# A change to a kernel

A Trainium2 kernel in raw Bass. Each change is traced through the code before it is run; then its result is given, and at the end why.

## The inputs

From the reference program:

~~~python
D_MODEL = 1024
BATCH = 1
SEQ = 512
DEPTH = 2
D_MIX = D_MODEL
D_LRU = D_MIX // 2
H_LRU = 8
LRU_BLK = D_LRU // H_LRU
CONV_W = 4
LRU_C = 8.0
D_NSA = D_MIX - D_LRU
HEAD_DIM = 64
N_HEADS = D_NSA // HEAD_DIM
N_KV = 2
GROUP = N_HEADS // N_KV
KV_W = N_KV * HEAD_DIM
CMP_LEN = 32
CMP_STRIDE = 16
CMP_HID = 256
SLC_BLK = 64
SLC_TOPK = 16
WINDOW = 512
WIN_QBLK = 128
SLC_QBLK = 64
ROPE_THETA = 10000.0
EPS = 1e-6
NEG = -1e30
FORCE_BONUS = 1e4
SCALE = HEAD_DIM ** -0.5
D_IN = 2 * D_LRU + 2 * D_NSA + 6 * KV_W + 3 * N_HEADS
kernel_name = 'hymba_griffin_nsa_hybrid'
F32 = jnp.float32
_drawn_inputs = setup_inputs
def setup_inputs(seed: int = 0) -> dict:
    key = jax.random.key(seed)
    ks = jax.random.split(key, 20)
    nrm = lambda k, shape, scale: jax.random.normal(k, shape, dtype=F32) * scale
    u = jax.random.uniform(ks[7], (DEPTH, D_LRU), dtype=F32, minval=0.9, maxval=0.999)
    a0 = u ** (1.0 / LRU_C)
    return {
        'x': nrm(ks[0], (BATCH, SEQ, D_MODEL), 1.0),
        'norm_g': 1.0 + nrm(ks[1], (DEPTH, D_MODEL), 0.02),
        'w_in': nrm(ks[2], (DEPTH, D_MODEL, D_IN), D_MODEL ** -0.5),
        'conv_w': nrm(ks[3], (DEPTH, CONV_W, D_LRU), CONV_W ** -0.5),
        'conv_b': nrm(ks[4], (DEPTH, D_LRU), 0.02),
        'lru_wa': nrm(ks[5], (DEPTH, H_LRU, LRU_BLK, LRU_BLK), LRU_BLK ** -0.5),
        'lru_ba': nrm(ks[6], (DEPTH, D_LRU), 0.02),
        'lru_wi': nrm(ks[8], (DEPTH, H_LRU, LRU_BLK, LRU_BLK), LRU_BLK ** -0.5),
        'lru_bi': nrm(ks[9], (DEPTH, D_LRU), 0.02),
        'lru_lambda': jnp.log(a0) - jnp.log1p(-a0),
        'cmp_pos_k': nrm(ks[10], (DEPTH, CMP_LEN, HEAD_DIM), 0.1),
        'cmp_pos_v': nrm(ks[11], (DEPTH, CMP_LEN, HEAD_DIM), 0.1),
        'cmp_k_w1': nrm(ks[12], (DEPTH, CMP_LEN * HEAD_DIM, CMP_HID), (CMP_LEN * HEAD_DIM) ** -0.5),
        'cmp_k_w2': nrm(ks[13], (DEPTH, CMP_HID, HEAD_DIM), CMP_HID ** -0.5),
        'cmp_v_w1': nrm(ks[14], (DEPTH, CMP_LEN * HEAD_DIM, CMP_HID), (CMP_LEN * HEAD_DIM) ** -0.5),
        'cmp_v_w2': nrm(ks[15], (DEPTH, CMP_HID, HEAD_DIM), CMP_HID ** -0.5),
        'w_out': nrm(ks[16], (DEPTH, D_MIX, D_MODEL), D_MIX ** -0.5),
        'final_g': 1.0 + nrm(ks[17], (D_MODEL,), 0.02),
    }
def setup_inputs(seed=0):
    import zlib
    import numpy as np
    out = dict(_drawn_inputs(seed))
    spreads = {}
    factors = {'norm_g': 4.944,
     'lru_ba': 8.0,
     'lru_bi': 8.0,
     'cmp_pos_k': 8.0,
     'cmp_pos_v': 3.366,
     'final_g': 2.875}
    for name, (base, spread) in spreads.items():
        noise = np.random.default_rng([zlib.crc32(name.encode()), seed]).standard_normal(out[name].shape)
        drawn = base * np.exp(spread * noise) if base else spread * noise
        out[name] = __import__('jax').numpy.asarray(drawn.astype(out[name].dtype))
    for name, factor in factors.items():
        out[name] = (out[name] * factor).astype(out[name].dtype)
    return out
~~~

## The kernel

This version passes the check below. Parts that the changes do not touch are left out, as marked.

~~~python
from contextlib import ExitStack
import numpy as np
import concourse.bass as bass
from concourse import mybir
F32, F32R, BF16 = mybir.dt.float32, mybir.dt.float32r, mybir.dt.bfloat16
ALU, ACT, AX = mybir.AluOpType, mybir.ActivationFunctionType, mybir.AxisListType
P = 128
D_MODEL, SEQ, DEPTH = 1024, 512, 2
D_LRU = D_NSA = 512
LRU_BLK, CONV_W = 64, 4
HD, N_KV, GROUP = 64, 2, 4
CMP_LEN, CMP_STRIDE, CMP_HID = 32, 16, 256
EPS, BIG = 1e-6, 1e30
KT = D_MODEL // P
TT = SEQ // P
CT = D_LRU // P
NC = SEQ // CMP_STRIDE - CMP_LEN // CMP_STRIDE + 1
NPAIR = CMP_LEN // 2
NCOL = N_KV * NC + 1
HT = CMP_HID // P
COL_U, COL_GL, COL_Q, COL_GN = 0, 512, 1024, 1536
COL_KC, COL_VC, COL_KS, COL_VS, COL_KW, COL_VW, COL_GATE = 2048, 2176, 2304, 2432, 2560, 2688, 2816
N_GATE = 24
PG, PFG, PCW, PCB, PBA, PBI, PLAM, NPAR = 0, 16, 24, 56, 64, 72, 80, 88
N_STAGE, N_RING, N_PT, N_E = 3, 2, 4, 3
FILL = {0: ("gn1",), 1: ("gn2",), 2: ("gn3",)}
def schedule():
    s = []
    for l in range(DEPTH):
        def z(*names):
            s.extend(("Z", l, name) for name in names)
        def c1(kv, *parts):
            s.extend(("C1", l, kv, part) for part in parts)
        z("gl0", "gl1", "kc")
        s.append(("FLAT", l, 0))
        z("vc")
        c1(0, 0, 1)
        z("u0")
        c1(0, 2, 3)
        s.append(("SILU", l, 0))
        z("u1")
        s.extend([("HID", l, 0), ("FLAT", l, 1), ("GATES", l, 0)])
        z("gl2")
        c1(1, 0, 1)
        s.append(("GATES", l, 1))
        z("gl3")
        c1(1, 2, 3)
        s.append(("SILU", l, 1))
        z("ks")
        s.extend([("HID", l, 1), ("LRU", l, 0)])
        z("u2")
        s.append(("ROPE", l, "ks"))
        z("kw")
        s.extend([("LOW", l, "ks"), ("GATES", l, 2)])
        z("u3")
        s.append(("ROPE", l, "kw"))
        z("q0")
        s.extend([("LOW", l, "kw"), ("GATES", l, 3)])
        z("vs")
        s.append(("LRU", l, 1))
        s.append(("ROPE", l, "q0"))
        z("q1")
        s.extend([("LOW", l, "q0"), ("TURN", l, "vs")])
        z("vw")
        s.append(("ROPE", l, "q1"))
        z("q2")
        s.extend([("LOW", l, "q1"), ("TURN", l, "vw")])
        z("gate")
        s.append(("ROPE", l, "q2"))
        z("q3")
        s.extend([("LOW", l, "q2"), ("TURN", l, "gate")])
        z("gn0")
        s.extend([("ROPE", l, "q3"), ("LOW", l, "q3")])
        n = 0
        for i in reversed(range(TT)):
            for b in range(2):
                for pair in range(2):
                    s.append(("UNIT", l, (i, b, pair), FILL.get(n, ())))
                    n += 1
                    if n == 3:
                        s.append(("CSOFT", l))
        s.append(("UNIT", l, None, ()))
        s += [("OUT", l, m) for m in range(KT)]
        s.append(("NORM", l))
    s.append(("FINAL",))
    return s
def stem(name):
    return name.rstrip("0123")
class Plan:
    def __init__(self, sched):
        self.split = []
        self.z = [(("X", m), "dve") for m in range(KT)]
        self.aux = [("params", "dve"), ("pos", "dve"), (("ss", -1), "dve"), (("rb", -1), "act")]
        self.e = []
        last = None
        for st in sched:
            k = st[0]
            if k in ("Z", "OUT"):
                self.chunk(st)
                if k == "Z" and stem(st[2]) != "u":
                    self.e.append(st[1:])
            elif k == "GATES":
                self.z += [((*st, "a"), "act"), ((*st, "i"), "act")]
            elif k == "C1" and st[3] == 3:
                self.aux.append((("C1", st[1], st[2]), "dve"))
            elif k == "HID":
                self.aux.append((st, "dve"))
            elif k == "TURN":
                self.aux.append((st, "act"))
            elif k == "ROPE" and stem(st[2]) == "q":
                self.aux.append((st, "dve"))
            elif k == "UNIT":
                for name in st[3]:
                    self.chunk(("Z", st[1], name))
                    self.e.append((st[1], name))
                if last and last[1:] == (1, 1):
                    self.e.append((st[1], f"y{last[0]}"))
                last = st[2]
            elif k == "NORM":
                self.aux += [(("ss", st[1]), "dve"), (("rb", st[1]), "act")]
            elif k == "FINAL":
                self.z += [(("F", m), "tok") for m in range(KT)]
        self.loads, n = self.split[:N_RING], N_RING
        for st in sched:
            if st[0] == "C1":
                self.loads.append(st)
            steps = self.steps_ahead(st)
            self.loads += self.split[n:n + steps]
            n += steps
        self.split_no = {key: n for n, key in enumerate(self.split)}
        self.load_no = {key: n for n, key in enumerate(self.loads)}
        self.z_no = {key: n for n, (key, _) in enumerate(self.z)}
        self.aux_no = {key: n for n, (key, _) in enumerate(self.aux)}
        self.e_no = {key: n for n, key in enumerate(self.e)}
        self.rope = [st[1:] for st in sched if st[0] == "ROPE"]
        self.rope_no = {key: n for n, key in enumerate(self.rope)}
        self.units = [(st[1], *st[2]) for st in sched if st[0] == "UNIT" and st[2]]
        self.unit_no = {key: n for n, key in enumerate(self.units)}
        self.turns, self.first_turn = 0, {}
        for key in self.units:
            self.first_turn[key] = self.turns
            self.turns += self.turns_of(key)
        self.silus, self.ropes, n_silu, n_rope = {}, {}, 0, 0
        for st in sched:
            names = st[2:] if st[0] == "Z" else st[3] if st[0] == "UNIT" else ()
            for name in names:
                if stem(name) in ("gl", "gn"):
                    self.silus[(st[1], name)], self.ropes[(st[1], name)] = n_silu, n_rope
                    n_silu += 1
            if st[0] == "ROPE":
                self.silus[st], self.ropes[st] = n_silu, n_rope
                n_rope += 1
        self.staged_at, count = {}, [0] * N_STAGE
        for n, key in enumerate(self.loads):
            count[n % N_STAGE] += 16 * self.pieces(key)
            self.staged_at[key] = count[n % N_STAGE]
    def chunk(self, st):
        self.split.append(st)
        self.z.append((st, "out" if st[0] == "OUT" else "dve"))
    @staticmethod
    def steps_ahead(st):
        return 1 if st[0] in ("Z", "OUT") else len(st[3]) if st[0] == "UNIT" else 0
    @staticmethod
    def turns_of(key):
        _, i, b, _ = key
        return i + 1 + (b == 1)
    @staticmethod
    def unit_order(turns):
        order = [("S", 0), ("S", 1), ("S", 2)]
        for k in range(turns + 1):
            if k < turns:
                order.append(("T", k))
            if k == 0:
                order.append(("S", 3))
            if 1 <= k <= turns:
                order.append(("W", k - 1))
        return order
    @staticmethod
    def pieces(key):
        if key[0] == "OUT":
            return 3
        return 2 if key[0] == "Z" and stem(key[2]) in ("q", "gn", "gate") else 1
    def freed(self, uses, n):
        who = uses[n][1]
        return who, sum(w == who for _, w in uses[:n + 1])
def hybrid_trunk(nc, x, norm_g, w_in, conv_w, conv_b, lru_wa, lru_ba, lru_wi, lru_bi, lru_lambda,
                 cmp_pos_k, cmp_pos_v, cmp_k_w1, cmp_k_w2, cmp_v_w1, cmp_v_w2, w_out, final_g,
                 rope_cos, rope_sin, out):
    sched = schedule()
    plan = Plan(sched)
    split_no, load_no, z_no, aux_no, e_no = plan.split_no, plan.load_no, plan.z_no, plan.aux_no, plan.e_no
    rope_no, unit_no, first_turn = plan.rope_no, plan.unit_no, plan.first_turn
    ctx = ExitStack()
    with ctx:
        def sb(name, shape, dt=F32):
            return ctx.enter_context(nc.sbuf_tensor(name, shape, dt))
        def sem(name):
            return ctx.enter_context(nc.semaphore(name))
        def psum(name, n):
            return [ctx.enter_context(nc.psum_tensor(f"{name}{k}", [P, SEQ], F32)) for k in range(n)]
        xT = sb("xT", [P, KT, SEQ])
        h_hi, h_lo = sb("h_hi", [P, KT, SEQ], F32R), sb("h_lo", [P, KT, SEQ], F32R)
        y_hi, y_lo = sb("y_hi", [P, KT, SEQ], F32R), sb("y_lo", [P, KT, SEQ], F32R)
        stage = sb("stage", [P, N_STAGE, KT * P])
        w_hi, w_lo = sb("w_hi", [P, N_RING, KT * P], F32R), sb("w_lo", [P, N_RING, KT * P], F32R)
        probs = sb("probs", [P, 8, SEQ])
        probsT = sb("probsT", [P, N_PT, SEQ])
        q_st = sb("q_st", [P, 8, SEQ], F32R)
        k_st = sb("k_st", [P, 2, N_KV, 2, SEQ], F32R)
        v_sb = sb("v_sb", [P, 2, TT, P])
        silu_g = sb("silu_g", [P, 4, SEQ])
        cosT, sinT = sb("cosT", [P, SEQ]), sb("sinT", [P, SEQ])
        ident, ones = sb("ident", [P, P]), sb("ones", [P, P])
        ident_b, causal_b = sb("ident_b", [P, P], BF16), sb("causal_b", [P, P], BF16)
        E = sb("E", [P, N_E, SEQ])
        swp = sb("swp", [P, SEQ])
        rstd = sb("rstd", [P, SEQ])
        upad = sb("upad", [P, SEQ + CONV_W - 1])
        cmpb = sb("cmpb", [P, NPAIR * NCOL])
        bd = sb("bd", [P, CT, 2, P])
        w2 = sb("w2", [P, 2, HT, HD])
        par, posT = sb("par", [P, NPAR]), sb("posT", [P, 2, DEPTH, NPAIR])
        hb, hid = sb("hb", [P, HT, NCOL]), sb("hid", [P, HT, NCOL - 1])
        kc_bd, vc_sb = sb("kc_bd", [P, N_KV * NC]), sb("vc_sb", [NC, N_KV, HD])
        mask_c, row_ok = sb("mask_c", [P, TT, NC]), sb("row_ok", [P, TT])
        gates = sb("gates", [P, TT, N_GATE])
        mn, rs, coef = sb("mn", [P, 2, 4]), sb("rs", [P, 2, 4]), sb("coef", [P, 2, 4])
        mnc, rsc = sb("mnc", [P, TT, 8]), sb("rsc", [P, TT, 8])
        soft = sb("soft", [P, 5, 8])
        nsp, psp = sb("nsp", [P, 8]), sb("psp", [P, 8])
        hba, hbi = sb("hba", [P, 8]), sb("hbi", [P, 8])
        ms, mhalf, rt = sb("ms", [P, TT]), sb("mhalf", [P, TT]), sb("rt", [P, TT])
        par_row, pos_row = E[:, 0, 0:P], E[:, 0, P:2 * P]
        flat = cmpb[:, :].rearrange("p (j c) -> p j c", c=NCOL)
        sc = cmpb[:, 0:TT * 8 * NC].rearrange("p (i h c) -> p i h c", i=TT, c=NC)
        x_tok = probs[:, :, :].rearrange("p (t a) n -> p t (a n)", t=TT)
        sq_tmp, sq_acc = swp, upad[:, CONV_W - 1:]
        diag = probs[:, 0, :]
        UC, A = [probs[:, 0, :], probs[:, 1, :]], [probs[:, 2, :], probs[:, 3, :]]
        M, IU = [probs[:, 4, :], probs[:, 5, :]], [probs[:, 6, :], probs[:, 7, :]]
        THR, THI, TH, SQ = (probsT[:, n, :] for n in range(4))
        z_ps, s_ps, t_ps = psum("z_ps", 2), psum("s_ps", 2), psum("t_ps", 2)
        (o_ps,), (a_ps,) = psum("o_ps", 1), psum("a_ps", 1)
        s_ps.append(a_ps)
        x_in, par_in, tab_in, small_in = sem("x_in"), sem("par_in"), sem("tab_in"), sem("small_in")
        staged = [sem(f"staged{k}") for k in range(N_STAGE)]
        stored = sem("stored")
        hi_split, lo_pool, lo_dve, cmp_used = sem("hi_split"), sem("lo_pool"), sem("lo_dve"), sem("cmp_used")
        z_full, z_dve, z_act = sem("z_full"), sem("z_dve"), sem("z_act")
        a_full, a_dve, a_act = sem("a_full"), sem("a_dve"), sem("a_act")
        s_full, t_full = sem("s_full"), sem("t_full")
        dve_link, pool_link = sem("dve_link"), sem("pool_link")
        first_consts = sem("first_consts")
        consts, lam_ok, exp_lam, lru_par = sem("consts"), sem("lam_ok"), sem("exp_lam"), sem("lru_par")
        x_new, h_hi_ok, h_lo_ok = sem("x_new"), sem("h_hi_ok"), sem("h_lo_ok")
        squared, sq_added, root_ok, diag_ok = sem("squared"), sem("sq_added"), sem("root_ok"), sem("diag_ok")
        gate_tanh, silu_ok = sem("gate_tanh"), sem("silu_ok")
        conv_ok, a_ok, th_ok, sq_ok, m_ok, root_m = sem("conv_ok"), sem("a_ok"), sem("th_ok"), sem("sq_ok"), sem("m_ok"), sem("root_m")
        ylru_ok, ylru_hi, ylru_lo = sem("ylru_ok"), sem("ylru_hi"), sem("ylru_lo")
        flat_ok, hid_in, hid_tanh, hid_ok = sem("flat_ok"), sem("hid_in"), sem("hid_tanh"), sem("hid_ok")
        rot_ok, rope_hi, rope_lo = sem("rot_ok"), sem("rope_hi"), sem("rope_lo")
        cs_sub, cs_exp, cs_ok = sem("cs_sub"), sem("cs_exp"), sem("cs_ok")
        min_ok, exp_ok, p_ok, pt_act, pt_dve, pv_done = sem("min_ok"), sem("exp_ok"), sem("p_ok"), sem("pt_act"), sem("pt_dve"), sem("pv_done")
        ynsa_ok, ynsa_hi, ynsa_lo = sem("ynsa_ok"), sem("ynsa_hi"), sem("ynsa_lo")
        fin_ok, tok_ok = sem("fin_ok"), sem("tok_ok")
        z_free, a_free = {"dve": z_dve, "act": z_act, "out": x_new, "tok": tok_ok}, {"dve": a_dve, "act": a_act}
        N_CONST = 8
        def wait_z(eng, key):
            n = z_no[key]
            if n >= 2:
                who, count = plan.freed(plan.z, n - 2)
                eng.wait_ge(z_free[who], count)
        def wait_aux(eng, key):
            n = aux_no[key]
            if n >= 1:
                who, count = plan.freed(plan.aux, n - 1)
                eng.wait_ge(a_free[who], count)
        def z_bank(key):
            return z_ps[z_no[key] % 2]
        def e_slot(key):
            return E[:, e_no[key] % N_E, :]
        def stage_of(key):
            return stage[:, load_no[key] % N_STAGE, :]
        def units_before(l):
            return 4 * TT * l
        def turns_before(l):
            return plan.turns // DEPTH * l
        def wait_low(eng, n):
            is_out = plan.split[n][0] == "OUT"
            count = sum((key[0] == "OUT") == is_out for key in plan.split[:n + 1])
            eng.wait_ge(lo_dve if is_out else lo_pool, count)
        def head(unit, j):
            return GROUP * (j // 2) + 2 * unit[3] + j % 2
        def wait_turned(eng, n):
            eng.wait_ge(pt_dve if n % 2 else pt_act, n // 2 + 1)
        def chunk_done(n):
            return z_no[plan.split[n]] + 1
        block = ctx.enter_context(nc.Block())
        @block.sync
        def _(sync):
# ... lines 301 to 314 left out
            def load(n):
                key = plan.loads[n]
                if n >= N_STAGE:
                    old = plan.loads[n - N_STAGE]
                    if old[0] == "C1":
                        if old[3] == 3:
                            sync.wait_ge(a_full, aux_no[old[:3]] + 1)
                        else:
                            sync.wait_ge(cmp_used, 3 * (2 * old[1] + old[2]) + old[3] + 1)
# ... lines 324 to 345 left out
                if stem(name) in ("q", "gn"):
                    at = (COL_Q if stem(name) == "q" else COL_GN) + int(name[-1]) * HD
                    for g in range(N_KV):
                        src = w[:, :, at + g * GROUP * HD:at + g * GROUP * HD + HD]
                        sync.dma_start(dst[:, :, g * HD:(g + 1) * HD], src).then_inc(done, 16)
                elif name == "gate":
                    sync.dma_start(dst[:, :, 0:N_GATE], w[:, :, COL_GATE:COL_GATE + N_GATE]).then_inc(done, 16)
                    sync.dma_start(dst[:, :, N_GATE:P], w[:, :, COL_GATE - P + N_GATE:COL_GATE]).then_inc(done, 16)
# ... lines 354 to 358 left out
            def small_weights(l):
                if l == 0:
                    sync.wait_ge(consts, N_CONST)
                else:
                    sync.wait_ge(z_full, z_no[("GATES", l - 1, CT - 1, "i")] + 1)
                    sync.wait_ge(a_dve, plan.freed(plan.aux, aux_no[("HID", l - 1, 1)])[1])
                for ab, w in enumerate((lru_wa, lru_wi)):
                    for h in range(2):
                        sync.dma_start(bd[h * HD:(h + 1) * HD, :, ab, h * HD:(h + 1) * HD],
                                       w[l].rearrange("(t h) i j -> h i t j", h=2)[h]).then_inc(small_in, 16)
                for kv, w in enumerate((cmp_k_w2, cmp_v_w2)):
                    sync.dma_start(w2[:, kv, :, :], w[l].rearrange("(m p) d -> p m d", p=P)).then_inc(small_in, 16)
# ... lines 371 to 390 left out
        def _(pool):
            links = [0]
            def link(ins):
                links[0] += 1
                ins.then_inc(pool_link, 1)
                pool.wait_ge(pool_link, links[0])
# ... lines 397 to 416 left out
            def split_lo(n):
                pool.wait_ge(hi_split, n + 1)
                if n >= N_RING:
                    pool.wait_ge(z_full, chunk_done(n - N_RING))
                pool.tensor_tensor(w_lo[:, n % N_RING, :], stage_of(plan.split[n]),
                                   w_hi[:, n % N_RING, :].bitcast(F32), ALU.subtract).then_inc(lo_pool, 1)
            def add_square(tag, m):
                n = (tag + 1) * KT + m
                pool.wait_ge(squared, n + 1)
                if m == 0:
                    pool.tensor_copy(sq_acc, sq_tmp[:, :]).then_inc(sq_added, 1)
                else:
                    pool.wait_ge(sq_added, n)
                    pool.tensor_tensor(sq_acc, sq_acc, sq_tmp[:, :], ALU.add).then_inc(sq_added, 1)
            def root(tag):
                pool.wait_ge(a_dve, plan.freed(plan.aux, aux_no[("ss", tag)])[1])
                pool.tensor_tensor(rt[:, :], ms[:, :], mhalf[:, :], ALU.pow).then_inc(root_ok, 1)
            split_lo(0)
# ... lines 435 to 465 left out
        def _(act):
            def split_hi(n):
                key = plan.split[n]
                act.wait_ge(staged[load_no[key] % N_STAGE], plan.staged_at[key])
                if n >= N_RING:
                    act.wait_ge(z_full, chunk_done(n - N_RING))
                act.activation(w_hi[:, n % N_RING, :], stage_of(key), ACT.Copy).then_inc(hi_split, 1)
            def norm_tile(tag, m):
                n = (tag + 1) * KT + m
                if tag + 1 < DEPTH:
                    col = PG + n
                    act.activation(h_hi[:, m, :], xT[:, m, :], ACT.Copy, scale=par[:, col:col + 1]).then_inc(h_hi_ok, 1)
                if n >= 1:
                    act.wait_ge(sq_added, n)
                act.activation(sq_tmp[:, :], xT[:, m, :], ACT.Square).then_inc(squared, 1)
            def rstd_in(tag):
                act.wait_ge(a_full, aux_no[("rb", tag)] + 1)
                act.activation(rstd[:, :], a_ps[:, :], ACT.Copy).then_inc(a_act, 1)
            def silu_tanh(l, name, n):
                act.wait_ge(z_dve, plan.freed(plan.z, z_no[("Z", l, name)])[1])
                if name == "gl0":
                    act.wait_ge(sq_added, KT * (l + 1))
                if n >= 1:
                    act.wait_ge(silu_ok, n)
                if plan.ropes[(l, name)]:
                    act.wait_ge(rot_ok, plan.ropes[(l, name)])
                act.activation(swp[:, :], e_slot((l, name)), ACT.Tanh, scale=0.5).then_inc(gate_tanh, 1)
# ... lines 493 to 496 left out
            split = N_RING
            act.wait_ge(a_dve, 2)
            act.wait_ge(lam_ok, 1)
            act.activation(soft[:, 2, :], soft[:, 1, :], ACT.Exp, scale=-1.0).then_inc(exp_lam, 1)
# ... lines 501 to 504 left out
            for st in sched:
# ... lines 506 to 513 left out
                elif kind == "GATES":
# ... lines 515 to 523 left out
                    act.activation(THI, z_bank((*st, "i"))[:, :], ACT.Tanh, bias=hbi[:, n:n + 1], scale=0.5).then_inc(z_act, 1)
                    act.wait_ge(z_act, plan.freed(plan.z, z_no[(*st, "i")])[1])
                    act.activation(A[t % 2], THR, ACT.Exp, bias=nsp[:, n:n + 1], scale=nsp[:, n:n + 1]).then_inc(a_ok, 1)
                    act.activation(TH, THR, ACT.Tanh, bias=psp[:, n:n + 1], scale=psp[:, n:n + 1]).then_inc(th_ok, 1)
# ... lines 528 to 537 left out
                elif kind == "SILU":
                    c = 2 * st[1] + st[2]
                    act.wait_ge(hid_in, c + 1)
                    act.activation(hid[:, :, :], hb[:, :, 0:NCOL - 1], ACT.Tanh, scale=0.5).then_inc(hid_tanh, 1)
                elif kind == "ROPE":
                    n = rope_no[st[1:]]
                    act.wait_ge(rot_ok, n + 1)
# ... lines 545 to 556 left out
                    ins.then_inc(rope_hi, 1)
                elif kind == "TURN":
                    _, l, name = st
                    act.wait_ge(a_full, aux_no[st] + 1)
                    if l >= 1:
                        act.wait_ge(pv_done, turns_before(l))
                    if name == "gate":
                        act.activation(gates[:, :, :], a_ps[:, 0:TT * N_GATE].rearrange("p (t n) -> p t n", t=TT),
                                       ACT.Tanh, scale=0.5).then_inc(a_act, 1)
                    else:
                        act.activation(v_sb[:, 0 if name == "vs" else 1, :, :],
                                       a_ps[:, :].rearrange("p (t n) -> p t n", t=TT), ACT.Copy).then_inc(a_act, 1)
                elif kind == "CSOFT":
                    act.wait_ge(cs_sub, st[1] + 1)
# ... lines 571 to 616 left out
        def _(dve):
            links = [0]
            def link(ins):
                links[0] += 1
                ins.then_inc(dve_link, 1)
                dve.wait_ge(dve_link, links[0])
            def h_low(tag, m):
                n = (tag + 1) * KT + m
                dve.wait_ge(h_hi_ok, n + 1)
                dve.scalar_tensor_tensor(out=h_lo[:, m, :], in0=xT[:, m, :], scalar=par[:, PG + n:PG + n + 1],
                                         in1=h_hi[:, m, :].bitcast(F32), op0=ALU.mult, op1=ALU.subtract).then_inc(h_lo_ok, 1)
            def split_lo(n):
                if plan.split[n][0] == "OUT":
                    dve.wait_ge(hi_split, n + 1)
                    dve.tensor_tensor(w_lo[:, n % N_RING, :], stage_of(plan.split[n]),
                                      w_hi[:, n % N_RING, :].bitcast(F32), ALU.subtract).then_inc(lo_dve, 1)
            def mean_square(tag):
                dve.wait_ge(a_full, aux_no[("ss", tag)] + 1)
                dve.tensor_scalar(ms[:, :], a_ps[:, 0:TT], 1.0 / D_MODEL, EPS, ALU.mult, ALU.add).then_inc(a_dve, 1)
            def diagonal(tag):
                dve.wait_ge(root_ok, tag + 2)
                for t in range(TT):
                    ins = dve.tensor_scalar(diag[:, t * P:(t + 1) * P], ident[:, :], rt[:, t:t + 1], None, ALU.mult)
                ins.then_inc(diag_ok, 1)
            def wait_e(key):
# ... lines 642 to 647 left out
                elif name in ("kc", "vc"):
                    dve.wait_ge(flat_ok, 2 * l + (name == "vc") + 1)
                elif name in ("vs", "vw", "gate"):
                    dve.wait_ge(a_full, aux_no[("TURN", l, name)] + 1)
                elif stem(name) in ("gl", "gn"):
                    dve.wait_ge(silu_ok, plan.silus[(l, name)] + 1)
                elif stem(name) == "y":
                    dve.wait_ge(ynsa_lo, TT * l + TT - int(name[-1]))
            def silu(l, name, n):
                dve.wait_ge(gate_tanh, n + 1)
                dve.scalar_tensor_tensor(out=silu_g[:, int(name[-1]), :], in0=swp[:, :], scalar=1.0,
                                         in1=e_slot((l, name)), op0=ALU.add, op1=ALU.mult).then_inc(silu_ok, 1)
            def projected(st):
# ... lines 661 to 670 left out
                if name == "gl0":
                    dve.wait_ge(a_act, plan.freed(plan.aux, aux_no[("rb", l - 1)])[1])
                if stem(name) == "q":
                    dve.scalar_tensor_tensor(out=dst, in0=z_bank(st)[:, :], scalar=-(HD ** -0.5), in1=rstd[:, :],
                                             op0=ALU.mult, op1=ALU.mult).then_inc(z_dve, 1)
                else:
                    dve.tensor_tensor(dst, z_bank(st)[:, :], rstd[:, :], ALU.mult).then_inc(z_dve, 1)
                dve.wait_ge(z_dve, plan.freed(plan.z, z_no[st])[1])
            dve.wait_ge(a_full, aux_no["params"] + 1)
            dve.tensor_copy(par[:, :], a_ps[:, 0:NPAR]).then_inc(a_dve, 1)
            dve.wait_ge(a_full, aux_no["pos"] + 1)
            dve.tensor_copy(posT[:, :, :, :], a_ps[:, 0:2 * DEPTH * NPAIR]
                            .rearrange("p (v l j) -> p v l j", v=2, l=DEPTH)).then_inc(a_dve, 1)
            dve.wait_ge(a_dve, 2)
            dve.tensor_scalar(hba[:, :], par[:, PBA:PBA + 8], 0.5, None, ALU.mult)
            dve.tensor_scalar(hbi[:, :], par[:, PBI:PBI + 8], 0.5, None, ALU.mult)
# ... lines 687 to 714 left out
            for st in sched:
# ... lines 716 to 728 left out
                        def tap(j):
                            c = PCW + (CONV_W * l + j) * CT + t
                            return upad[:, j:j + SEQ], par[:, c:c + 1]
# ... lines 732 to 757 left out
                elif kind == "FLAT":
# ... lines 759 to 761 left out
                    if c >= 1:
                        dve.wait_ge(a_full, aux_no[("C1", (c - 1) // 2, (c - 1) % 2)] + 1)
                    if kv == 0 and l >= 1:
                        dve.wait_ge(t_full, turns_before(l))
# ... lines 766 to 772 left out
                elif kind == "SILU":
                    _, l, kv = st
                    c = 2 * l + kv
                    dve.wait_ge(a_full, aux_no[("C1", l, kv)] + 1)
                    dve.tensor_copy(hb[:, :, :], a_ps[:, 0:HT * (NCOL + 1)].rearrange("p (m c) -> p m c", m=HT)[:, :, 0:NCOL]).then_inc(a_dve, 1)
                    dve.wait_ge(a_dve, plan.freed(plan.aux, aux_no[("C1", l, kv)])[1])
                    for m in range(HT):
                        ins = dve.tensor_scalar(hb[:, m, 0:NCOL - 1], hb[:, m, 0:NCOL - 1], hb[:, m, NCOL - 1:NCOL], None, ALU.add)
# ... lines 781 to 784 left out
                elif kind == "HID":
                    _, l, kv = st
                    dve.wait_ge(a_full, aux_no[st] + 1)
                    if kv == 0:
                        dve.tensor_scalar(kc_bd[0:HD, 0:NC], a_ps[0:HD, 0:NC], 0.5, None, ALU.mult)
                        dve.tensor_scalar(kc_bd[HD:P, NC:2 * NC], a_ps[HD:P, NC:2 * NC], 0.5, None, ALU.mult).then_inc(a_dve, 1)
                    else:
                        dve.tensor_scalar(vc_sb[:, :, :], a_ps[0:NC, 0:P].rearrange("p (g d) -> p g d", g=N_KV), 0.5, None,
                                          ALU.mult).then_inc(a_dve, 1)
                elif kind == "ROPE":
                    _, l, name = st
                    n, e = rope_no[(l, name)], e_slot((l, name))
                    if stem(name) == "q":
                        r = int(name[-1])
                        dve.wait_ge(a_full, aux_no[st] + 1)
                        dve.tensor_tensor(sc[:, :, 2 * r:2 * r + 2, :],
                                          a_ps[:, 0:TT * N_KV * NC].rearrange("p (i g c) -> p i g c", i=TT, g=N_KV),
                                          mask_c[:, :, :].rearrange("p i (a c) -> p i a c", a=1).to_broadcast([P, TT, N_KV, NC]),
                                          ALU.add).then_inc(a_dve, 1)
                    if n >= 1:
                        dve.wait_ge(rot_ok, n)
# ... lines 806 to 812 left out
                    dve.tensor_tensor(e, e, swp[:, :], ALU.add).then_inc(rot_ok, 1)
                elif kind == "LOW":
                    _, l, name = st
                    n, e = rope_no[(l, name)], e_slot((l, name))
# ... lines 817 to 827 left out
                    ins.then_inc(rope_lo, 1)
                elif kind == "TURN" and st[2] == "gate":
                    dve.wait_ge(a_act, plan.freed(plan.aux, aux_no[st])[1])
                    link(dve.tensor_scalar(gates[:, :, :], gates[:, :, :], 1.0, 0.5, ALU.add, ALU.mult))
                elif kind == "CSOFT":
                    l = st[1]
                    dve.wait_ge(a_dve, plan.freed(plan.aux, aux_no[("ROPE", l, "q3")])[1])
                    link(dve.tensor_reduce(mnc[:, :, :], sc[:, :, :, :], AX.X, ALU.min))
                    sc3 = sc[:, :, :, :].rearrange("p i h c -> p (i h) c")
                    def spread(v):
                        return v[:, :, :].rearrange("p i (h a) -> p (i h) a", a=1).to_broadcast([P, TT * 8, NC])
# ... lines 839 to 848 left out
                elif kind == "UNIT":
# ... lines 850 to 865 left out
                    if unit:
# ... lines 867 to 871 left out
                        link(dve.reciprocal(c, rs[:, u % 2, :]))
                        gate = gates[:, i, :].rearrange("p (g r b) -> p b g r", g=N_KV, b=3)[:, 1 + b, :, 2 * pair:2 * pair + 2]
                        c4 = c.rearrange("p (g r) -> p g r", g=N_KV)
                        link(dve.tensor_tensor(c4, c4, gate, ALU.mult))
                        for j in range(4):
                            ph = probs[:, 4 * (u % 2) + j, 0:W]
# ... lines 878 to 881 left out
                        projected(("Z", l, name))
                        silu(l, name, plan.silus[(l, name)])
                    if last and last[2:] == (1, 1):
                        i = last[1]
                        n = TT * l + TT - 1 - i
                        key = (l, f"y{i}")
                        e = e_slot(key).rearrange("p (r q) -> p r q", r=GROUP)
                        dve.wait_ge(pv_done, first_turn[last] + plan.turns_of(last))
                        wait_e(key)
                        dve.scalar_tensor_tensor(out=e, in0=o_ps[:, :].rearrange("p (r q) -> p r q", r=GROUP), scalar=0.5,
                                                 in1=silu_g[:, :, i * P:(i + 1) * P], op0=ALU.mult, op1=ALU.mult).then_inc(ynsa_ok, 1)
                        dve.wait_ge(ynsa_hi, n + 1)
                        dve.tensor_tensor(y_lo[:, CT:KT, i * P:(i + 1) * P], e,
                                          y_hi[:, CT:KT, i * P:(i + 1) * P].bitcast(F32), ALU.subtract).then_inc(ynsa_lo, 1)
                    last = (l, *unit) if unit else None
                elif kind == "OUT":
                    _, l, m = st
                    dve.wait_ge(z_full, z_no[st] + 1)
                    dve.tensor_tensor(xT[:, m, :], xT[:, m, :], z_bank(st)[:, :], ALU.add).then_inc(x_new, 1)
                    if l + 1 < DEPTH:
                        h_low(l, m)
                elif kind == "NORM":
                    mean_square(st[1])
                    diagonal(st[1])
                elif kind == "FINAL":
                    dve.wait_ge(a_act, plan.freed(plan.aux, aux_no[("rb", DEPTH - 1)])[1])
                    for m in range(KT):
                        dve.scalar_tensor_tensor(out=xT[:, m, :], in0=xT[:, m, :], scalar=par[:, PFG + m:PFG + m + 1],
                                                 in1=rstd[:, :], op0=ALU.mult, op1=ALU.mult).then_inc(fin_ok, 1)
        @block.tensor
        def _(pe):
            def z_product(key, first, last):
                n = split_no[key]
                slot, bank = n % N_RING, z_bank(key)
                l, is_out = key[1], key[0] == "OUT"
                x_hi, x_lo = (y_hi, y_lo) if is_out else (h_hi, h_lo)
                if first == 0:
                    pe.wait_ge(hi_split, n + 1)
                    wait_low(pe, n)
                    wait_z(pe, key)
                for at in range(first, last):
                    k, part = divmod(at, 3)
                    if part == 0 and not is_out and key[2] == "gl0":
                        pe.wait_ge(h_lo_ok, KT * l + k + 1)
                    w = (w_hi, w_hi, w_lo)[part]
                    act_in = (x_hi, x_lo, x_hi)[part]
                    ins = pe.matmul(bank[:, :], w[:, slot, k * P:(k + 1) * P], act_in[:, k, :],
                                    start=(at == 0), stop=(at == 3 * KT - 1))
                if last == 3 * KT:
                    ins.then_inc(z_full, 1)
            def sum_squares(tag):
                wait_aux(pe, ("ss", tag))
                pe.wait_ge(sq_added, KT * (tag + 2))
                for t in range(TT):
                    ins = pe.matmul(a_ps[:, t:t + 1], sq_acc[:, t * P:(t + 1) * P], ones[:, 0:1], start=True, stop=True)
                ins.then_inc(a_full, 1)
            def spread_rstd(tag):
                wait_aux(pe, ("rb", tag))
                pe.wait_ge(diag_ok, tag + 2)
                pe.matmul(a_ps[:, :], ones[:, :], diag, start=True, stop=True).then_inc(a_full, 1)
            def scores(u, j):
                l, i, b, _ = plan.units[u]
                h = head(plan.units[u], j)
                n, W, g = 4 * u + j, P * (i + 1), h // GROUP
                if n >= 3:
                    pe.wait_ge(exp_ok, n - 2)
                q = q_st[:, h, i * P:(i + 1) * P]
                bank = s_ps[n % 3]
                pe.matmul(bank[:, 0:W], q, k_st[:, b, g, 0, 0:W], start=True, stop=False)
                pe.matmul(bank[:, W - P:W], ident_b[:, :], causal_b[:, :], start=False, stop=False)
                pe.matmul(bank[:, 0:W], q, k_st[:, b, g, 1, 0:W], start=False, stop=True).then_inc(s_full, 1)
            def turn(key, k):
                l, i, b, pair = key
                u, n = unit_no[key], first_turn[key] + k
                bank = t_ps[n % 2]
                if n >= 2:
                    wait_turned(pe, n - 2)
                if k == 0:
                    pe.wait_ge(p_ok, 4 * (u + 1))
                if k > i:
                    pe.wait_ge(cs_ok, l + 1)
                for j in range(4):
                    if k <= i:
                        ins = pe.transpose(bank[:, j * P:(j + 1) * P], probs[:, 4 * (u % 2) + j, k * P:(k + 1) * P], ident[:, :])
                    else:
                        g, r = divmod(head(key, j), GROUP)
                        ins = pe.transpose(bank[0:NC, j * P:(j + 1) * P], sc[:, i, 2 * r + g, :], ident[:, :])
                ins.then_inc(t_full, 1)
            def weigh(key, k):
                l, i, b, pair = key
                n = first_turn[key] + k
                wait_turned(pe, n)
                first = b == 0 and k == 0 and pair == 0
                done = TT * l + TT - 1 - i
                if first and done >= 1:
                    pe.wait_ge(ynsa_ok, done)
                for g in range(N_KV):
                    if k <= i:
                        v, rows = v_sb[:, b, k, g * HD:(g + 1) * HD], P
                    else:
                        v, rows = vc_sb[:, g, :], NC
                    ins = pe.matmul(o_ps[g * HD:(g + 1) * HD, pair * 2 * P:(pair + 1) * 2 * P], v,
                                    probsT[0:rows, n % N_PT, g * 2 * P:(g + 1) * 2 * P],
                                    start=first, stop=(k > i), skip_group_check=True)
                ins.then_inc(pv_done, 1)
            pe.wait_ge(first_consts, 1)
            pe.wait_ge(par_in, 16 * 9)
            pe.transpose(a_ps[:, 0:NPAR], par_row[0:NPAR, :], ident[0:NPAR, 0:NPAR]).then_inc(a_full, 1)
            wait_aux(pe, "pos")
            n_pos = 2 * DEPTH * NPAIR
            pe.transpose(a_ps[:, 0:n_pos], pos_row[0:n_pos, :], ident[0:n_pos, 0:n_pos]).then_inc(a_full, 1)
            pe.wait_ge(x_in, 16 * TT)
            for m in range(KT):
                wait_z(pe, ("X", m))
                for t in range(TT):
                    ins = pe.transpose(z_bank(("X", m))[:, t * P:(t + 1) * P], x_tok[:, t, m * P:(m + 1) * P], ident[:, :])
                ins.then_inc(z_full, 1)
            last = None
            for st in sched:
                kind = st[0]
                if kind in ("Z", "OUT"):
                    if kind == "OUT" and st[2] == 0:
                        pe.wait_ge(ylru_lo, CT * (st[1] + 1))
                        pe.wait_ge(ynsa_lo, TT * (st[1] + 1))
                    z_product(st, 0, 3 * KT)
                    if kind == "Z" and st[2] == "gl0":
                        sum_squares(st[1] - 1)
                    if kind == "Z" and st[2] == "gl1":
                        spread_rstd(st[1] - 1)
                elif kind == "NORM" and st[1] == DEPTH - 1:
                    sum_squares(st[1])
                    spread_rstd(st[1])
                elif kind == "GATES":
                    _, l, t = st
                    pe.wait_ge(conv_ok, CT * l + t + 1)
                    if t == 0:
                        pe.wait_ge(small_in, 96 * (l + 1))
                    for ab, which in enumerate("ai"):
                        wait_z(pe, (*st, which))
                        pe.matmul(z_bank((*st, which))[:, :], bd[:, t, ab, :], UC[t % 2], start=True, stop=True).then_inc(z_full, 1)
                elif kind == "C1":
                    _, l, kv, part = st
                    if part == 0:
                        wait_aux(pe, ("C1", l, kv))
                        pe.wait_ge(flat_ok, 2 * l + kv + 1)
                    pe.wait_ge(staged[load_no[st] % N_STAGE], plan.staged_at[st])
                    w1 = stage_of(st).rearrange("p (j n) -> p j n", j=4)
                    for j in range(4):
                        for m in range(HT):
                            ins = pe.matmul(a_ps[:, m * (NCOL + 1):m * (NCOL + 1) + NCOL], w1[:, j, m * P:(m + 1) * P],
                                            flat[:, 4 * part + j, :], start=(part == j == m == 0),
                                            stop=(part == 3 and j == 3), skip_group_check=True)
                    ins.then_inc(a_full if part == 3 else cmp_used, 1)
                elif kind == "HID":
                    _, l, kv = st
                    wait_aux(pe, st)
                    pe.wait_ge(small_in, 96 * (l + 1))
                    pe.wait_ge(hid_ok, 2 * l + kv + 1)
                    for g in range(N_KV):
                        for m in range(HT):
                            h = hid[:, m, g * NC:(g + 1) * NC]
                            if kv == 0:
                                o, a, b = a_ps[g * HD:(g + 1) * HD, g * NC:(g + 1) * NC], w2[:, kv, m, :], h
                            else:
                                o, a, b = a_ps[0:NC, g * HD:(g + 1) * HD], h, w2[:, kv, m, :]
                            ins = pe.matmul(o, a, b, start=(m == 0), stop=(m == HT - 1), skip_group_check=True)
                    ins.then_inc(a_full, 1)
                elif kind == "TURN":
                    _, l, name = st
                    who, count = plan.freed(plan.z, z_no[("Z", l, name)])
                    pe.wait_ge(z_free[who], count)
                    wait_aux(pe, st)
                    e = e_slot((l, name))
                    rows = N_GATE if name == "gate" else P
                    for t in range(TT):
                        ins = pe.transpose(a_ps[:, t * rows:(t + 1) * rows], e[0:rows, t * P:(t + 1) * P], ident[0:rows, 0:rows])
                    ins.then_inc(a_full, 1)
                elif kind == "ROPE" and stem(st[2]) == "q":
                    _, l, name = st
                    who, count = plan.freed(plan.z, z_no[("Z", l, name)])
                    pe.wait_ge(z_free[who], count)
                    wait_aux(pe, st)
                    for i in range(TT):
                        ins = pe.matmul(a_ps[:, i * N_KV * NC:(i + 1) * N_KV * NC], e_slot((l, name))[:, i * P:(i + 1) * P],
                                        kc_bd[:, :], start=True, stop=True)
                    ins.then_inc(a_full, 1)
                elif kind == "UNIT":
                    _, l, unit, fill = st
                    if unit and unit_no[(l, *unit)] == units_before(l):
                        pe.wait_ge(consts, N_CONST)
                        pe.wait_ge(a_dve, plan.freed(plan.aux, aux_no[("ROPE", l, "q3")])[1])
                        pe.wait_ge(rope_hi, 6 * (l + 1))
                        pe.wait_ge(rope_lo, 6 * (l + 1))
                    for what, k in plan.unit_order(plan.turns_of(last) if last else 0):
                        if what == "S" and unit:
                            scores(unit_no[(l, *unit)], k)
                            if k >= 1:
                                for name in fill:
                                    z_product(("Z", l, name), (k - 1) * KT, k * KT)
                        elif what == "T" and last:
                            turn(last, k)
                        elif what == "W" and last:
                            weigh(last, k)
                    last = (l, *unit) if unit else None
                elif kind == "FINAL":
                    for m in range(KT):
                        wait_z(pe, ("F", m))
                        pe.wait_ge(fin_ok, m + 1)
                        for t in range(TT):
                            ins = pe.transpose(z_bank(("F", m))[:, t * P:(t + 1) * P], xT[:, m, t * P:(t + 1) * P], ident[:, :])
                        ins.then_inc(z_full, 1)
_INS = ["x", "norm_g", "w_in", "conv_w", "conv_b", "lru_wa", "lru_ba", "lru_wi", "lru_bi", "lru_lambda",
        "cmp_pos_k", "cmp_pos_v", "cmp_k_w1", "cmp_k_w2", "cmp_v_w1", "cmp_v_w2", "w_out", "final_g"]
def rope_tables():
    inv = np.float32(1.0) / np.float32(10000.0) ** (np.arange(0, HD, 2, dtype=np.float32) / np.float32(HD))
    ang = (np.arange(SEQ, dtype=np.float32)[:, None] * inv[None, :].astype(np.float32)).astype(np.float32)
    c, s = np.cos(ang).T.astype(np.float32), np.sin(ang).T.astype(np.float32)
    return np.ascontiguousarray(np.concatenate([c] * 4)), np.ascontiguousarray(np.concatenate([s, -s] * 2))
def kernel(**inputs):
    import concourse.bacc as bacc
    from concourse.bass_utils import run_bass_kernel_spmd
    nc = bacc.Bacc("TRN2", target_bir_lowering=False, num_devices=1)
    arrays, args = {}, []
    named = [(name, np.ascontiguousarray(inputs[name])) for name in _INS]
    for name, a in [*named, *zip(("rope_cos", "rope_sin"), rope_tables())]:
        arrays[f"in_{name}"] = a
        args.append(nc.dram_tensor(f"in_{name}", a.shape, mybir.dt.from_np(a.dtype), kind="ExternalInput").ap())
    args.append(nc.dram_tensor("out", (1, SEQ, D_MODEL), F32, kind="ExternalOutput").ap())
    hybrid_trunk(nc, *args)
    return run_bass_kernel_spmd(nc, [arrays], core_ids=[0]).results[0]["out"]
~~~

## The check

Each version is built for the chip and then run in the instruction-level simulator with its race detector on. The run must end, and the outputs must be finite and agree with the reference within bounds. A version can fail by a data race, a semaphore race, a deadlock, NaN or inf, wrong values, a read of memory that it has not written, or a refusal by the build. The simulator fills memory that was never written with NaN and refuses most reads of bytes that still belong to an earlier tile.

## Change 1, to the kernel above

~~~diff
--- before.py
+++ after.py
@@ -65,12 +65,12 @@
         s.append(("ROPE", l, "q1"))
         z("q2")
         s.extend([("LOW", l, "q1"), ("TURN", l, "vw")])
+        z("q3")
+        s.append(("ROPE", l, "q2"))
         z("gate")
-        s.append(("ROPE", l, "q2"))
-        z("q3")
-        s.extend([("LOW", l, "q2"), ("TURN", l, "gate")])
+        s.extend([("LOW", l, "q2"), ("ROPE", l, "q3")])
         z("gn0")
-        s.extend([("ROPE", l, "q3"), ("LOW", l, "q3")])
+        s.extend([("LOW", l, "q3"), ("TURN", l, "gate")])
         n = 0
         for i in reversed(range(TT)):
             for b in range(2):
~~~

### Trace

1. The diff has one hunk, in `schedule()`. `z("q3")` moves before `ROPE q2`. `z("gate")` follows it. `ROPE q3` moves up beside `LOW q2`, ahead of `z("gn0")`. `TURN gate` moves behind `LOW q3` and becomes the last step before the units. Touched: order of the z banks, `E` slots, weight ring and stage, the `swp` sharing counts, and the aux order on bank `a_ps`.

2. Ring and stage. `split`, `loads`, `z` and their counts are derived from the schedule. Each Z step still advances one chunk, so the three chunks q3, gate, gn0 only permute. `pieces` is keyed by name (q, gate and gn all give 2), so `staged_at` follows. `load` is partly left out, but its printed copies also choose by name. This closes.

3. `E` slots, `N_E` = 3. With q0 as index e, the order is vs e+1, q1 e+2, vw e+3, q2 e+4, q3 e+5, gate e+6, gn0 e+7, gn1 e+8, gn2 e+9. Is each predecessor three back released?
 - q3 takes q1's slot; `LOW q1` precedes it on DVE.
 - gate takes vw's slot; printed `wait_e` code waits for `a_full` of TURN vw.
 - gn0 takes q2's slot; `LOW q2` now precedes it.
 - gn1 takes q3's slot; `LOW q3` precedes the units.
 - gn2 takes gate's slot, under the `a_full` wait of TURN gate.
 The q/k branch of `wait_e` is left out. No slot conflict shows.

4. `swp`. `self.ropes` for gn0 becomes 6 in layer 0 (was 5), and `self.silus` for `ROPE q3` becomes 4 (was 5). ACT's tanh for gn0 waits `rot_ok` 6. DVE increments that in `ROPE q3`, which is ahead of `z gn0` on DVE. No cycle arises there.

5. Could the new order deadlock? PE runs q3, ROPE q2, gate, ROPE q3, gn0, TURN gate, units. PE's `ROPE q3` waits for DVE to free ROPE q2's bank, and DVE does so after q3's projection. `TURN gate` waits for DVE to free ROPE q3, which DVE does before gn0. ACT reaches TURN gate after gn0's tanh, with all inputs already issued upstream. It proceeds.

6. `a_ps` at the border to the units. `s_ps.append(a_ps)` makes `a_ps` the third score bank. The aux tail was TURN gate ("act"), then ROPE q3 ("dve"); it is now ROPE q3, then TURN gate. The gate on PE is `pe.wait_ge(a_dve, plan.freed(plan.aux, aux_no[("ROPE", l, "q3")])[1])`, and it names ROPE q3 only. Does anything else hold PE until ACT has read the gate transposes?

7. Layer 0, unit 0, `last` None: order S0, S1, S2, S3. S0 and S1 use `s_ps[0]` and `s_ps[1]`. S2 has n = 2, writes `a_ps[:, 0:512]`, and has no `exp_ok` wait because n < 3. PE's other waits, `consts` apart:
 - `rope_hi` 6 comes from ACT's ROPE q3, ahead of ACT's TURN gate.
 - `rope_lo` 6 comes from DVE's `LOW q3`, ahead of DVE's TURN gate step, which is the one that waits `a_act`.
 - The gn1 fill after S1 waits `hi_split` for gn1. With `N_RING` = 2 that chunk is split around step gate, before TURN gate. Its `wait_low` depends on the same split. `wait_z` for gn1 asks that DVE freed gate's z bank.
 None follows ACT's read.

8. ACT's read is `act.activation(gates..., a_ps[:, 0:TT * N_GATE]...)`, columns 0 to 95, incrementing `a_act`. PE, after incrementing `a_full` for TURN gate, waits on no such `a_act` count before S2. PE's own S0, S1 and eight fill matmuls only make the read likely to come first. The Trainium skill's PSUM page says a TensorE write beside a ScalarE read in the same bank and quadrant is a collision that hardware does not arbitrate, and asks for semaphore guards by bank.

9. Layer 1: unit 16, j = 1 gives n = 65, 65 % 3 = 2, again `a_ps`. Its `exp_ok` wait for 63 refers to layer 0's scores (64 in total), so the gap repeats, with only S0 between. Previously the ROPE q3 wait covered it: PE's ROPE q3 had itself waited through `wait_aux` for ACT to free TURN gate, so one `a_dve` wait ordered both.

10. After the units, `("ss", l)` waits through `wait_aux` on TURN gate's release, so nothing later is broken. DVE's `gates` scaling is linked before the units use it.

11. Ranking: the unordered pair on `a_ps`, ACT's gate read against PE's S2 write in layer 0, stands on every schedule and is met first. If the write really overtook the read, gate values would be spoiled, but timing makes that less likely than a race report. A data race is forecast.

Verdict before the run: it fails with a data race (chance of passing: 6 in 100).

### Result

The version failed with a data race.

~~~text
PsumBankConflict: PSUM bank conflict (core 0): PE WRITE(a_ps0) and the earlier Activation READ(a_ps0) both use PSUM bank 7, partitions 0-31, and nothing orders them: the earlier instruction is Activation instruction #92 and engine PE is only synchronized with Activation instructions through #91.
Prior Instruction I-834 : ACT Activation wait:S[a_full]>=15 out=[dt.float32@gates_set:[[96, 128], [1, 96]]] in=[dt.float32@a_ps0_set:[[512, 128], [1, 96]], 0, 0.5, 0] func=ActivationFunctionType.Tanh  update:S[a_act]++1
Current Instruction I-4050 :  PE Matmult out=[dt.float32@a_ps0_set:[[512, 128], [1, 512]]] in=[dt.float32r@k_st_set+1024:[[4096, 128], [1, 512]], dt.float32r@q_st_set+2432:[[4096, 128], [1, 128]]] start_tensor_calc=True stop_tensor_calc=False tile_size=(128, 128) tile_position=(0, 0) 
~~~

## Trying a fix

Steps 6 to 8 found it: I-834, waiting `a_full` 15, is ACT's TURN gate read of `a_ps`; I-4050 is S2's first matmul. Activation #92 is that read, and PE is synchronized only through #91. Step 9's layer 1 gap needs the same `a_act` wait.

~~~diff
--- before.py
+++ after.py
@@ -1071,4 +1071,5 @@
                         pe.wait_ge(consts, N_CONST)
                         pe.wait_ge(a_dve, plan.freed(plan.aux, aux_no[("ROPE", l, "q3")])[1])
+                        pe.wait_ge(a_act, plan.freed(plan.aux, aux_no[("TURN", l, "gate")])[1])
                         pe.wait_ge(rope_hi, 6 * (l + 1))
                         pe.wait_ge(rope_lo, 6 * (l + 1))
~~~

PE now waits for `a_act` 4 in layer 0 and 8 in layer 1 before any score, so both reads precede the third score bank's writes. ACT needs only TURN gate's `a_full` and, in layer 1, layer 0's `pv_done`, both already issued by PE, so no cycle arises. The remaining risk is a hidden fault of the new order in the left-out branch of `wait_e` or the `swp` waits; both look sound. Chance of passing: 91 in 100.

The patched version passed the check.

The run confirms that the added `a_act` wait orders PE's scores behind ACT's gate read; the patched version was not run on a chip. The patch cures the fault. It also holds back work that does not write `a_ps`: S0, S1 and the fill matmuls after S1 in layer 0, and S0 in layer 1, where S1 already writes `a_ps`. The forecast's "ACT needs only" leaves out ACT's earlier steps, such as gn0's tanh, which wait on DVE. Its "both look sound" guesses at left-out lines.

## Why change 1 failed

`a_ps` is both the aux bank and, through `s_ps.append(a_ps)`, the third score bank, so the wait before a layer's first unit must cover the last aux use. Before the change that use was ROPE q3, and PE's own `wait_aux` for it had already waited for ACT to free TURN gate. After the change TURN gate is the last use, and the wait still names ROPE q3.

The Trainium skill's PSUM page says TensorE writing and ScalarE reading one bank and quadrant at once collide without arbitration, so on a chip an overlap would raise a hardware error and could spoil the gate values read; the timing was not run.

The trace in hindsight. The forecast was right. Steps 6 to 8 decided it, and they hold.

Recounted for layer 0: gn0's rope count goes from 5 to 6 and ROPE q3's silu count from 5 to 4. Unit 16, j = 1 gives n = 65 on bank 2 with an `exp_ok` wait of 63.

The patched version settles steps 2 to 5 for the check: no ring, `E` slot, `swp` or deadlock fault showed. Parts rested on left-out lines: `load` in step 2, `wait_e` in step 3, and ACT's split timing for gn1 in step 7. Step 9's layer 1 repeat is cured by the same added line, since it takes its count from `l`. The timing remarks in steps 8 and 11 are guesses.

To carry over. When reordering the uses of a shared PSUM bank, find every wait that names one particular use as the last and check that the use is still last, or that other waits order the next user behind the new last one. A wait on an earlier use does not by itself cover a later one.
